# Semaphore counting for the MoE scatter path: staged rows, transposed selection, scatter matmuls and adds into x

A Trainium2 kernel in raw Bass, reviewed for correctness before it was run.

## The reference

~~~python
import jax, jax.numpy as jnp
from jax import lax
import numpy as np
D_MODEL = 1024
BATCH = 1
SEQ = 256
DEPTH = 2
MEM_LEN = 256
ATTN_HEADS = 8
ATTN_WIDTH = D_MODEL // 2
ATTN_HEAD_DIM = ATTN_WIDTH // ATTN_HEADS
POOL_GROUPS = 4
POOL_WIDTH = D_MODEL // 4
POOL_GROUP_DIM = POOL_WIDTH // POOL_GROUPS
POOL_WINDOWS = (2, 4, 8, 16)
CONV_GROUPS = 4
CONV_WIDTH = D_MODEL // 4
CONV_K = 3
MIX_WIDTH = ATTN_WIDTH + POOL_WIDTH + CONV_WIDTH
IN_SPLIT_WIDTHS = (ATTN_WIDTH, ATTN_WIDTH, ATTN_WIDTH, POOL_WIDTH, CONV_WIDTH, CONV_WIDTH, CONV_WIDTH)
IN_PROJ_WIDTH = sum(IN_SPLIT_WIDTHS)
DILATED_BRANCHES = ((128, 1), (512, 4), (2048, 16))
MAX_WINDOW = 2048
Q_BLOCK = 128
NEG_INF = -1e30
REL_BUCKETS = 32
REL_MAX_DIST = 128
XATTN_HEADS = 4
XATTN_HEAD_DIM = 128
XATTN_WIDTH = XATTN_HEADS * XATTN_HEAD_DIM
D_FF_DENSE = 2816
N_EXPERTS = 8
TOP_K = 2
D_FF_EXPERT = 3584
N_DENSE = (DEPTH + 1) // 2
N_MOE = DEPTH // 2
EPS = 1e-6
kernel_name = "hybrid_dilated_pool_conv_moe_trunk"
def rmsnorm(x, g):
    xf = x.astype(jnp.float32)
    xf = xf * lax.rsqrt(jnp.mean(xf * xf, axis=-1, keepdims=True) + EPS)
    return xf.astype(x.dtype) * g
def _t5_causal_bucket(dist):
    max_exact = REL_BUCKETS // 2
    d = np.maximum(dist, 1).astype(np.float32)
    large = max_exact + (np.log(d / max_exact) / np.log(REL_MAX_DIST / max_exact)
                         * (REL_BUCKETS - max_exact)).astype(np.int32)
    large = np.minimum(large, REL_BUCKETS - 1)
    return np.where(dist < max_exact, dist, large).astype(np.int32)
def dilated_attention(q, k, v, rel_bias):
    B, S, H, Dh = q.shape
    scale = Dh ** -0.5
    span = Q_BLOCK + MAX_WINDOW
    k_pad = jnp.pad(k, ((0, 0), (MAX_WINDOW, 0), (0, 0), (0, 0)))
    v_pad = jnp.pad(v, ((0, 0), (MAX_WINDOW, 0), (0, 0), (0, 0)))
    q_loc = np.arange(Q_BLOCK)
    branches = []
    for window, dil in DILATED_BRANCHES:
        offs = dil * np.arange(window // dil + 1)
        idx = q_loc[:, None] + MAX_WINDOW - offs[None, :]
        rel_pos = q_loc[:, None] - offs[None, :]
        bias = rel_bias[_t5_causal_bucket(offs)].T.astype(jnp.float32)
        branches.append((idx, rel_pos, bias))
    def block(i):
        t0 = i * Q_BLOCK
        qb = lax.dynamic_slice_in_dim(q, t0, Q_BLOCK, axis=1)
        kb = lax.dynamic_slice_in_dim(k_pad, t0, span, axis=1)
        vb = lax.dynamic_slice_in_dim(v_pad, t0, span, axis=1)
        outs, lses = [], []
        for idx, rel_pos, bias in branches:
            kg = kb[:, idx]
            vg = vb[:, idx]
            logits = jnp.einsum('bqhd,bqjhd->bhqj', qb, kg).astype(jnp.float32) * scale
            logits = logits + bias[None, :, None, :]
            valid = (t0 + rel_pos) >= 0
            logits = jnp.where(valid[None, None], logits, NEG_INF)
            lse = jax.nn.logsumexp(logits, axis=-1)
            p = jnp.exp(logits - lse[..., None]).astype(vg.dtype)
            outs.append(jnp.einsum('bhqj,bqjhd->bqhd', p, vg))
            lses.append(lse)
        w = jax.nn.softmax(jnp.stack(lses, axis=0), axis=0)
        w = jnp.transpose(w, (0, 1, 3, 2))[..., None].astype(q.dtype)
        return jnp.sum(w * jnp.stack(outs, axis=0), axis=0)
    out = lax.map(block, jnp.arange(S // Q_BLOCK))
    return jnp.transpose(out, (1, 0, 2, 3, 4)).reshape(B, S, H * Dh)
def multiscale_pool(u, pool_w, pool_scale):
    B, S, _ = u.shape
    uf = u.astype(jnp.float32).reshape(B, S, POOL_GROUPS, POOL_GROUP_DIM)
    csum = jnp.cumsum(uf, axis=1)
    count_base = jnp.arange(1, S + 1, dtype=jnp.float32)
    outs = []
    for g, w in enumerate(POOL_WINDOWS):
        c = csum[:, :, g]
        lag = jnp.pad(c, ((0, 0), (w, 0), (0, 0)))[:, :S]
        mean = (c - lag) / jnp.minimum(count_base, float(w))[None, :, None]
        outs.append(mean - uf[:, :, g])
    pooled = jnp.stack(outs, axis=2).astype(u.dtype)
    mixed = jnp.einsum('bsgc,gcd->bsgd', pooled, pool_w).reshape(B, S, POOL_WIDTH)
    return mixed * pool_scale
def gated_short_conv(b_gate, c_gate, h, conv_w):
    u = c_gate * h
    y = conv_w[0] * u
    for tap in range(1, CONV_K):
        y = y + conv_w[tap] * jnp.pad(u, ((0, 0), (tap, 0), (0, 0)))[:, :-tap]
    return b_gate * y
def hybrid_mixer(xn, w_in, conv_w, pool_w, pool_scale, w_out, rel_bias):
    B, S, _ = xn.shape
    proj = xn @ w_in
    split_pts = np.cumsum(IN_SPLIT_WIDTHS)[:-1].tolist()
    q, k, v, u_pool, b_gate, c_gate, h_conv = jnp.split(proj, split_pts, axis=-1)
    heads = lambda t: t.reshape(B, S, ATTN_HEADS, ATTN_HEAD_DIM)
    y_attn = dilated_attention(heads(q), heads(k), heads(v), rel_bias)
    y_pool = multiscale_pool(u_pool, pool_w, pool_scale)
    y_conv = gated_short_conv(b_gate, c_gate, h_conv, conv_w)
    y = jnp.concatenate([y_attn, y_pool, y_conv], axis=-1)
    return y @ w_out
def memory_cross_attention(xn, mem_n, wq, wkv, wo):
    B, S, _ = xn.shape
    M = mem_n.shape[1]
    q = (xn @ wq).reshape(B, S, XATTN_HEADS, XATTN_HEAD_DIM)
    k, v = jnp.split(mem_n @ wkv, 2, axis=-1)
    k = k.reshape(B, M, XATTN_HEADS, XATTN_HEAD_DIM)
    v = v.reshape(B, M, XATTN_HEADS, XATTN_HEAD_DIM)
    logits = jnp.einsum('bshd,bmhd->bhsm', q, k).astype(jnp.float32) * (XATTN_HEAD_DIM ** -0.5)
    p = jax.nn.softmax(logits, axis=-1).astype(v.dtype)
    o = jnp.einsum('bhsm,bmhd->bshd', p, v).reshape(B, S, XATTN_WIDTH)
    return o @ wo
def swiglu(x, w13, w2):
    g, u = jnp.split(x @ w13, 2, axis=-1)
    return (jax.nn.silu(g) * u) @ w2
def moe_swiglu(xn, router_w, w13, w2):
    B, S, D = xn.shape
    xt = xn.reshape(B * S, D)
    logits = (xt @ router_w).astype(jnp.float32)
    top_vals, top_idx = lax.top_k(logits, TOP_K)
    top_p = jax.nn.softmax(top_vals, axis=-1)
    gates = jnp.sum(jax.nn.one_hot(top_idx, N_EXPERTS, dtype=jnp.float32) * top_p[..., None],
                    axis=1).astype(xn.dtype)
    out = jnp.zeros_like(xt)
    for e in range(N_EXPERTS):
        out = out + gates[:, e:e + 1] * swiglu(xt, w13[e], w2[e])
    return out.reshape(B, S, D)
def setup_inputs(seed: int = 0) -> dict:
    key = jax.random.key(seed)
    ks = jax.random.split(key, 24)
    f32 = jnp.float32
    def w(k, shape, fan_in):
        return jax.random.normal(k, shape, f32) * (fan_in ** -0.5)
    def gain(k, shape):
        return 1.0 + 0.02 * jax.random.normal(k, shape, f32)
    return {
        "x": jax.random.normal(ks[0], (BATCH, SEQ, D_MODEL), f32),
        "mem": jax.random.normal(ks[1], (BATCH, MEM_LEN, D_MODEL), f32),
        "rel_bias": 0.5 * jax.random.normal(ks[2], (REL_BUCKETS, ATTN_HEADS), f32),
        "mem_norm_g": gain(ks[3], (D_MODEL,)),
        "mix_norm_g": gain(ks[4], (DEPTH, D_MODEL)),
        "w_in": w(ks[5], (DEPTH, D_MODEL, IN_PROJ_WIDTH), D_MODEL),
        "conv_w": w(ks[6], (DEPTH, CONV_K, CONV_WIDTH), CONV_K),
        "pool_w": w(ks[7], (DEPTH, POOL_GROUPS, POOL_GROUP_DIM, POOL_GROUP_DIM), POOL_GROUP_DIM),
        "pool_scale": gain(ks[8], (DEPTH, POOL_WIDTH)) + 0.1 * jax.random.normal(ks[9], (DEPTH, POOL_WIDTH), f32),
        "w_out": w(ks[10], (DEPTH, MIX_WIDTH, D_MODEL), MIX_WIDTH),
        "xattn_norm_g": gain(ks[11], (DEPTH, D_MODEL)),
        "wq_x": w(ks[12], (DEPTH, D_MODEL, XATTN_WIDTH), D_MODEL),
        "wkv_x": w(ks[13], (DEPTH, D_MODEL, 2 * XATTN_WIDTH), D_MODEL),
        "wo_x": w(ks[14], (DEPTH, XATTN_WIDTH, D_MODEL), XATTN_WIDTH),
        "ffn_norm_g": gain(ks[15], (DEPTH, D_MODEL)),
        "w13_dense": w(ks[16], (N_DENSE, D_MODEL, 2 * D_FF_DENSE), D_MODEL),
        "w2_dense": w(ks[17], (N_DENSE, D_FF_DENSE, D_MODEL), D_FF_DENSE),
        "router_w": w(ks[18], (N_MOE, D_MODEL, N_EXPERTS), D_MODEL),
        "w13_moe": w(ks[19], (N_MOE, N_EXPERTS, D_MODEL, 2 * D_FF_EXPERT), D_MODEL),
        "w2_moe": w(ks[20], (N_MOE, N_EXPERTS, D_FF_EXPERT, D_MODEL), D_FF_EXPERT),
        "final_norm_g": gain(ks[21], (D_MODEL,)),
    }
def reference(x, mem, rel_bias, mem_norm_g, mix_norm_g, w_in, conv_w, pool_w, pool_scale,
              w_out, xattn_norm_g, wq_x, wkv_x, wo_x, ffn_norm_g, w13_dense, w2_dense,
              router_w, w13_moe, w2_moe, final_norm_g):
    mem_n = rmsnorm(mem, mem_norm_g)
    for layer in range(DEPTH):
        x = x + hybrid_mixer(rmsnorm(x, mix_norm_g[layer]), w_in[layer], conv_w[layer],
                             pool_w[layer], pool_scale[layer], w_out[layer], rel_bias)
        x = x + memory_cross_attention(rmsnorm(x, xattn_norm_g[layer]), mem_n,
                                       wq_x[layer], wkv_x[layer], wo_x[layer])
        hn = rmsnorm(x, ffn_norm_g[layer])
        if layer % 2 == 0:
            x = x + swiglu(hn, w13_dense[layer // 2], w2_dense[layer // 2])
        else:
            x = x + moe_swiglu(hn, router_w[layer // 2], w13_moe[layer // 2], w2_moe[layer // 2])
    return rmsnorm(x, final_norm_g)
_drawn_inputs = setup_inputs
def setup_inputs(seed=0):
    import zlib
    import numpy as np
    out = dict(_drawn_inputs(seed))
    spreads = {}
    factors = {'mem_norm_g': 4.799, 'xattn_norm_g': 8.0, 'final_norm_g': 7.555, 'ffn_norm_g': 3.043}
    for name, (base, spread) in spreads.items():
        noise = np.random.default_rng([zlib.crc32(name.encode()), seed]).standard_normal(out[name].shape)
        drawn = base * np.exp(spread * noise) if base else spread * noise
        out[name] = __import__('jax').numpy.asarray(drawn.astype(out[name].dtype))
    for name, factor in factors.items():
        out[name] = (out[name] * factor).astype(out[name].dtype)
    return out
~~~

## The kernel before

This version passed the check below.

Parts that the change does not touch are left out, as marked.

~~~python
from contextlib import ExitStack
import numpy as np
import concourse.bass as bass
from concourse import mybir
F32, F32R, I32, BF16 = mybir.dt.float32, mybir.dt.float32r, mybir.dt.int32, mybir.dt.bfloat16
ACT = mybir.ActivationFunctionType
ALU = mybir.AluOpType
AX = mybir.AxisListType
P = 128
D = 1024
KD = D // P
T = 256
NT = T // P
DEPTH = 2
EPS = 1e-6
HEADS, DH = 8, 64
PAIRS = HEADS // 2
WINDOWS = ((128, 1), (512, 4), (2048, 16))
BUCKETS, MAX_DIST = 32, 128
MASKED = -1e30
XHEADS, XDH = 4, 128
XW = XHEADS * XDH
XSCALE = XDH ** -0.5
IN_W = 2560
FD = 2816
FE = 3584
NE = 8
OVER = 3
ITEMS = NE + OVER
FT = 512
UNIT = 2048
RAW = 6
SPLIT = 3
LAYER_UNITS = 24
DENSE_UNITS = 36
ITEM_UNITS = 6 * (FE // FT)
DENSE_STEPS = FD // FT
ITEM_STEPS = FE // FT
MOE_BASE = DEPTH * LAYER_UNITS + DENSE_UNITS
DVE_LAYER = 52
SKEW_W = 384
# ... lines 42 to 47 left out
def shape_constants():
# ... lines 49 to 65 left out
    less8 = np.tile(np.arange(NE, dtype=np.float32) - NE, (P, NT, 1))
# ... lines 67 to 91 left out
def _build(nc, io, ctx):
    def sb(name, shape, dt=F32):
        return ctx.enter_context(nc.sbuf_tensor(name, shape, dt))
    sems = {}
    def sem(name):
        if name not in sems:
            sems[name] = ctx.enter_context(nc.semaphore(name))
# ... lines 99 to 154 left out
    S = prob[:, 0, 0:NT * P].rearrange("p (t r) -> p t r", t=NT)
    Sg = prob[:, 1, 0:NT * P].rearrange("p (t r) -> p t r", t=NT)
    SgT = probT[:, 0, 0:NT * P].rearrange("p (t r) -> p t r", t=NT)
    bank = [ctx.enter_context(nc.psum_tensor(f"bank{i}", [P, 512], F32)) for i in range(8)]
    skew = nc.dram_tensor("skew", [HEADS, P, SKEW_W], F32, kind="Internal")
# ... lines 160 to 181 left out
    SCATTER = (3, 1, 6, 7)
# ... lines 183 to 185 left out
    def hold(eng, name, count):
        eng.wait_ge(sem(name), count)
        eng.sem_inc(sem("held"), 1)
    @block.sync
    def _(sp):
# ... lines 191 to 299 left out
    def _(act):
# ... lines 301 to 393 left out
            for b in range(2):
                act.activation(qk[:, 0, 2 * b:2 * b + 2, :], bank[4 + b][:, :].rearrange("p (c t) -> p c t", c=2),
                               ACT.Copy).then_inc(sem("xq_sb"), 1)
            for h in range(XHEADS):
                act.wait_ge(sem("xmax"), l * XHEADS + h + 1)
                if h >= 2:
                    act.wait_ge(sem("xprobT_mm"), l * XHEADS + h - 1)
                for t in range(NT):
                    act.activation(prob[:, h % 2, t * T:(t + 1) * T], bank[6 + h % 2][:, t * T:(t + 1) * T], ACT.Exp,
                                   scale=XSCALE, bias=nmx[:, h % 2, t:t + 1],
                                   accum_out=den[:, t, h:h + 1]).then_inc(sem("xexp"), 1)
            for t in range(NT):
                act.wait_ge(sem("xyT_mm"), l * 2 + t + 1)
                act.activation(yT_hi[:, 0:4, t * P:(t + 1) * P], banks4(4 + t), ACT.Copy).then_inc(sem("xyT_hi"), 1)
            for u in range(20, 24):
                hi(st, u, 1024)
            act.preload_act_table_set("natural_log_exp_and_others")
            act.wait_ge(sem("x_ready"), l * 3 + 3)
            norm(l * 3 + 3, x, (4, 5, 6, 7), xT_hi)
            with act.If(l < 1):
                st = Stream(LAYER_UNITS, LAYER_UNITS // RAW)
                act.preload_act_table(ACT.Silu)
                for u in range(4):
                    hi(st, u)
                used(act, st, 3)
                silu_tiles(FT, NT, 2)
                with act.Fori(1, DENSE_STEPS) as j:
                    sj = Stream(LAYER_UNITS + (j - 1) * 6, LAYER_UNITS // RAW + (j - 1))
                    hi(sj, 4)
                    hi(sj, 5)
                    act.wait_ge(sem("hidT_mm"), j)
                    hidT_hi(FT, NT, 2)
                    for u in range(6, 10):
                        hi(sj, u)
                    used(act, sj, 7)
                    silu_tiles(FT, NT, 2)
                e = 4 + 6 * (DENSE_STEPS - 1)
                hi(st, e, 1024)
                hi(st, e + 1, 1024)
                act.wait_ge(sem("hidT_mm"), DENSE_STEPS)
                hidT_hi(FT, NT, 2)
                hi(st, e + 2, 1024)
                hi(st, e + 3, 1024)
                hi(st, e + 4)
                hi(st, e + 5)
                used(act, st, e + 3)
                silu_tiles(FT // 2, NT, 2)
                hi(st, e + 6, 1024)
                act.wait_ge(sem("hidT_mm"), DENSE_STEPS + 1)
                hidT_hi(FT // 2, NT, 2)
                hi(st, e + 7, 1024)
            act.nop()
        act.wait_ge(sem("router_in"), 32)
        act.activation(router_hi[:, :, :], router[:, :, :], ACT.Copy).then_inc(sem("router_hi"), 1)
        act.wait_ge(sem("top_diff"), 1)
        act.activation(top[:, 2, :], top[:, 1, :], ACT.Exp).then_inc(sem("top_exp"), 1)
        act.wait_ge(sem("info_ready"), 1)
        n_items = act.value_load(info[0:1, 0:1], min_val=NE, max_val=ITEMS)
        act.preload_act_table(ACT.Silu)
        def gathered_hi(i):
            for b in range(2):
                act.wait_ge(sem("gather_mm"), i * 2 + b + 1)
                act.activation(xgT_hi[:, 4 * b:4 * b + 4, :], banks4(6 + b), ACT.Copy).then_inc(sem("gather_hi"), 1)
        def rows_out(i):
            act.wait_ge(sem("unit_used"), i * (2 * ITEM_UNITS) + 2 * (MOE_BASE + SPLIT))
            for col in range(2):
                act.activation(y_sb[:, col * 512:(col + 1) * 512], bank[4 + col][:, :], ACT.Copy)\
                    .then_inc(sem("rows_sb"), 1)
        gathered_hi(0)
        MO = DENSE_STEPS + 1
        MT = NT * MO
        with act.Fori(0, ITEMS) as i:
            with act.If(n_items > i):
                st = Stream(i * ITEM_UNITS + MOE_BASE, i * (ITEM_UNITS // RAW) + MOE_BASE // RAW)
                hi(st, 0)
                hi(st, 1)
                with act.If(i > 0):
                    rows_out(i)
                hi(st, 2)
                hi(st, 3)
                used(act, st, 3)
                silu_tiles(FT, 1, 2)
                with act.Fori(1, ITEM_STEPS) as j:
                    sj = Stream(i * ITEM_UNITS + (j - 1) * 6 + MOE_BASE,
                                i * (ITEM_UNITS // RAW) + (j - 1) + MOE_BASE // RAW)
                    hi(sj, 4)
                    hi(sj, 5)
                    act.wait_ge(sem("hidT_mm"), i * ITEM_STEPS + j + MO)
                    hidT_hi(FT, 1, 2)
                    for u in range(6, 10):
                        hi(sj, u)
                    used(act, sj, 7)
                    silu_tiles(FT, 1, 2)
                e = 4 + 6 * (ITEM_STEPS - 1)
                hi(st, e)
                hi(st, e + 1)
                act.wait_ge(sem("hidT_mm"), i * ITEM_STEPS + ITEM_STEPS + MO)
                hidT_hi(FT, 1, 2)
                gathered_hi(i + 1)
            act.nop()
        rows_out(n_items)
        act.preload_act_table_set("natural_log_exp_and_others")
        act.wait_ge(sem("x_final"), 1)
        norm(3 * DEPTH + 1, x, None, None)
    @block.vector
    def _(dve):
        c = Chain(dve, sem("dve_step"))
        def lo(st, u, width=UNIT):
            n = width // 2
            for half in range(2):
                dve.wait_ge(sem("unit_hi"), st.upto(u, half))
                dve.tensor_tensor(w_lo[:, u % SPLIT, half, 0:n], raw[:, u % RAW, half * n:(half + 1) * n],
                                  w_hi[:, u % SPLIT, half, 0:n].bitcast(F32), ALU.subtract)\
                    .then_inc(sem("raw_free"), 1)
        def rest(out, src, hi_part):
            return dve.tensor_tensor(out, src, hi_part.bitcast(F32), ALU.subtract)
        def norm(m, src, banks, dst_hi, dst_lo):
            dve.tensor_tensor_reduce(xn[:, 0, :], src[:, 0, :], src[:, 0, :], 1.0, 0.0, ALU.mult, ALU.add,
                                     ss[:, 0:1]).then_inc(sem("square_dve"), 1)
            dve.wait_ge(sem("square_dve"), m + 1)
            dve.wait_ge(sem("rstd_guess"), m + 1)
            c.step(dve.tensor_scalar(nw[:, 0, :], ss[:, :], 1.0 / D, EPS, ALU.mult, ALU.add))
            c.link(dve.tensor_tensor(nw[:, 1, :], r0[:, :], r0[:, :], ALU.mult))
            c.link(dve.tensor_tensor(nw[:, 2, :], nw[:, 0, :], nw[:, 1, :], ALU.mult))
            c.link(dve.tensor_scalar(nw[:, 1, :], nw[:, 2, :], -0.5, 1.5, ALU.mult, ALU.add))
            c.link(dve.tensor_tensor(rstd[:, :], r0[:, :], nw[:, 1, :], ALU.mult))
            dve.wait_ge(sem("gain_in"), m * 16 + 16)
            for t in range(NT):
                dve.scalar_tensor_tensor(xn[:, t, :], src[:, t, :], rstd[:, t:t + 1], g_row[:, :],
                                         ALU.mult, ALU.mult).then_inc(sem("xn_ready"), 1)
            for i in range(4 if banks else 0):
                t, half = i // 2, i % 2
                dve.wait_ge(sem("xT_hi"), m * 4 + i + 1)
                s = (slice(None), slice(4 * half, 4 * half + 4), slice(t * P, (t + 1) * P))
                rest(dst_lo[s], banks4(banks[i]), dst_hi[s]).then_inc(sem("xT_lo"), 1)
        def add_to_x(st, units, first_bank):
            for col in range(2):
# ... lines 531 to 540 left out
        def hidT_lo(width, tiles, g_bank, his):
            n = width // P
            for t in range(tiles):
                dve.wait_ge(sem("hidT_hi"), his + (t + 1))
                s = (slice(None), slice(0, n), slice(t * P, (t + 1) * P))
                rest(yT_lo[s], banks4(g_bank + t)[:, 0:n, :], yT_hi[s]).then_inc(sem("hidT_lo"), 1)
        dve.sem_inc(sem("raw_free"), 2 * RAW)
        dve.memset(eps_col[:, :], EPS).then_inc(sem("consts"), 1)
        dve.memset(zeros[:, :], 0.0).then_inc(sem("zeros"), 1)
# ... lines 550 to 558 left out
        dve.wait_ge(sem("x_in"), 16)
        dve.sem_inc(sem("x_ready"), 1)
        head = c.n
        with dve.Fori(0, DEPTH) as l:
# ... lines 563 to 576 left out
            A, B = pool_a[:, :, 16:], pool_b[:, :, 16:]
# ... lines 578 to 713 left out
        c.restart(head + DEPTH * DVE_LAYER)
        dve.wait_ge(sem("router_in"), 32)
        dve.wait_ge(sem("router_hi"), 1)
        rest(router_lo[:, :, :], router[:, :, :], router_hi[:, :, :]).then_inc(sem("router_lo"), 1)
        dve.wait_ge(sem("router_mm"), 1)
        def over_experts(ap):
            return ap.unsqueeze(2).broadcast_to([P, NT, NE])
        c.link(dve.tensor_copy(lg[:, :, :], bank[0][:, 0:NT * NE].rearrange("p (t e) -> p t e", t=NT)))
        def pick_first(best, place, out):
            c.link(dve.tensor_reduce(best, lg[:, :, :], AX.X, ALU.max))
            c.link(dve.tensor_tensor(tmp8[:, :, :], lg[:, :, :], over_experts(best), ALU.is_equal))
            c.link(dve.tensor_tensor(tmp8[:, :, :], tmp8[:, :, :], less8[:, :, :], ALU.mult))
            c.link(dve.tensor_reduce(place, tmp8[:, :, :], AX.X, ALU.min))
            c.link(dve.tensor_tensor(out, less8[:, :, :], over_experts(place), ALU.is_equal))
        pick_first(top[:, 0, :], top[:, 3, :], sel1[:, :, :])
        c.link(dve.scalar_tensor_tensor(lg[:, :, :], sel1[:, :, :], -3e38, lg[:, :, :], ALU.mult, ALU.add))
        pick_first(top[:, 4, :], top[:, 5, :], sel2[:, :, :])
        dve.tensor_tensor(top[:, 1, :], top[:, 4, :], top[:, 0, :], ALU.subtract).then_inc(sem("top_diff"), 1)
        dve.tensor_tensor(mask[:, :, :], sel1[:, :, :], sel2[:, :, :], ALU.add).then_inc(sem("mask"), 1)
        dve.wait_ge(sem("top_exp"), 1)
        c.link(dve.tensor_scalar(top[:, 6, :], top[:, 2, :], 1.0, None, ALU.add))
        c.link(dve.reciprocal(top[:, 7, :], top[:, 6, :]))
        c.link(dve.tensor_tensor(top[:, 6, :], top[:, 2, :], top[:, 7, :], ALU.mult))
        c.step(dve.tensor_tensor(sel1[:, :, :], sel1[:, :, :], over_experts(top[:, 7, :]), ALU.mult))
        c.link(dve.tensor_tensor(sel2[:, :, :], sel2[:, :, :], over_experts(top[:, 6, :]), ALU.mult))
        c.link(dve.tensor_tensor(gates[:, :, :], sel1[:, :, :], sel2[:, :, :], ALU.add))
        dve.wait_ge(sem("rank_mm"), 1)
        dve.wait_ge(sem("mask"), 1)
        rank = bank[1][:, 0:NT * NE].rearrange("p (t e) -> p t e", t=NT)
        c.link(dve.scalar_tensor_tensor(tmp8[:, :, :], rank, 1.0, mask[:, :, :], ALU.add, ALU.mult))
        c.link(dve.tensor_scalar(tmp8[:, :, :], tmp8[:, :, :], -1.0, None, ALU.add))
        c.step(dve.tensor_copy(places[:, 0:NE, 0, :].rearrange("p e t -> p t e"), tmp8[:, :, :]))
        c.step(dve.tensor_copy(places[:, 0:NE, 1, :].rearrange("p e t -> p t e"), gates[:, :, :]))
        c.link(dve.tensor_scalar(over[:, :], bank[1][:, 2 * NE:3 * NE], float(P), None, ALU.is_gt))
        c.link(dve.tensor_reduce(first[:, 0:1], over[:, :], AX.X, ALU.add))
        c.link(dve.tensor_scalar(first[:, 0:1], first[:, 0:1], float(NE), None, ALU.add))
        c.link(dve.tensor_scalar(lg[:, :, :], tmp8[:, :, :], -float(P - 1), None, ALU.add))
        for k in range(OVER):
            c.link(dve.tensor_tensor(pick[:, k, :], over[:, :], less8[:, 0, :], ALU.mult))
            c.link(dve.tensor_reduce(first[:, k + 1:k + 2], pick[:, k, :], AX.X, ALU.min))
            c.link(dve.tensor_scalar(pick[:, k, :], less8[:, 0, :], first[:, k + 1:k + 2], None, ALU.is_equal))
            c.link(dve.tensor_tensor(over[:, :], over[:, :], pick[:, k, :], ALU.subtract))
            picked = pick[:, k, :].unsqueeze(1).broadcast_to([P, NT, NE])
            c.link(dve.tensor_tensor(tmp8[:, :, :], lg[:, :, :], picked, ALU.mult))
            c.link(dve.tensor_reduce(top[:, 0, :], tmp8[:, :, :], AX.X, ALU.add))
            c.step(dve.tensor_scalar(places[:, NE + k, 0, :], top[:, 0, :], -1.0, None, ALU.add))
            c.link(dve.tensor_tensor(tmp8[:, :, :], gates[:, :, :], picked, ALU.mult))
            c.link(dve.tensor_reduce(places[:, NE + k, 1, :], tmp8[:, :, :], AX.X, ALU.add))
        c.link(dve.tensor_scalar(first[:, 1:OVER + 1], first[:, 1:OVER + 1], float(NE), float(NE - 1), ALU.add, ALU.min))
        dve.tensor_copy(info[0:1, :], first[0:1, :]).then_inc(sem("info_ready"), 1)
        dve.wait_ge(sem("info_ready"), 1)
        n_items = dve.value_load(info[0:1, 0:1], min_val=NE, max_val=ITEMS)
        def select(out, places_of, with_gate):
            for t in range(NT):
                if with_gate:
                    last = dve.tensor_scalar(out[:, t, :], iota, places_of[:, 0, t:t + 1], places_of[:, 1, t:t + 1],
                                             ALU.is_equal, ALU.mult)
                else:
                    last = dve.tensor_scalar(out[:, t, :], iota, places_of[:, 0, t:t + 1], None, ALU.is_equal)
            return last
        def gathered_lo(i):
            for b in range(2):
                dve.wait_ge(sem("gather_hi"), i * 2 + b + 1)
                rest(xgT_lo[:, 4 * b:4 * b + 4, :], banks4(6 + b), xgT_hi[:, 4 * b:4 * b + 4, :])\
                    .then_inc(sem("gather_lo"), 1)
        def add_rows(i):
            for n in range(4):
                t, s = n // 2, slice(n % 2 * 512, (n % 2 + 1) * 512)
                dve.wait_ge(sem(f"scatter_mm{n}"), i)
                dve.tensor_tensor(x[:, t, s], x[:, t, s], bank[SCATTER[n]][:, :], ALU.add)\
                    .then_inc(sem("scatter_add"), 1)
        dve.wait_ge(sem("dve_step"), head + DEPTH * DVE_LAYER + c.n)
        select(S, places[:, 0, :, :], False).then_inc(sem("select"), 1)
        gathered_lo(0)
        routed = head + DEPTH * DVE_LAYER + c.n
        MO = DENSE_STEPS + 1
        MT = NT * MO
        ITEM_CHAIN = 1
        with dve.Fori(0, ITEMS) as i:
            with dve.If(n_items > i):
                c.restart(i * ITEM_CHAIN + routed)
                st = Stream(i * ITEM_UNITS + MOE_BASE, i * (ITEM_UNITS // RAW) + MOE_BASE // RAW)
                for u in range(3):
                    lo(st, u)
                with dve.If(i > 0):
                    add_rows(i)
                lo(st, 3)
                gate_tiles(FT, 1, i * ITEM_STEPS + MT)
                c.link(dve.tensor_copy(now[:, :, :, :], places[:, bass.ds(i, 2), :, :]))
                select(Sg, now[:, 0, :, :], True).then_inc(sem("select_gated"), 1)
                dve.wait_ge(sem("gather_mm"), i * 2 + 2)
                select(S, now[:, 1, :, :], False).then_inc(sem("select"), 1)
                with dve.Fori(1, ITEM_STEPS) as j:
                    sj = Stream(i * ITEM_UNITS + (j - 1) * 6 + MOE_BASE,
                                i * (ITEM_UNITS // RAW) + (j - 1) + MOE_BASE // RAW)
                    lo(sj, 4)
                    lo(sj, 5)
                    hidT_lo(FT, 1, 2, i * ITEM_STEPS + (j - 1) + MT)
                    for u in range(6, 10):
                        lo(sj, u)
                    gate_tiles(FT, 1, i * ITEM_STEPS + j + MT)
                e = 4 + 6 * (ITEM_STEPS - 1)
                lo(st, e)
                lo(st, e + 1)
                hidT_lo(FT, 1, 2, i * ITEM_STEPS + (ITEM_STEPS - 1) + MT)
                dve.wait_ge(sem("select_mm"), i + 1)
                dve.tensor_copy(SgT[:, :, :], bank[1][:, 0:NT * P].rearrange("p (t r) -> p t r", t=NT))\
                    .then_inc(sem("SgT"), 1)
                gathered_lo(i + 1)
            dve.nop()
        add_rows(n_items)
        hold(dve, "scatter_add", n_items * 4)
        dve.sem_inc(sem("x_final"), 1)
        c.restart(n_items * ITEM_CHAIN + routed)
        norm(3 * DEPTH + 1, x, None, None, None)
    @block.tensor
    def _(pe):
        def passes(out, hi_l, lo_l, hi_r, lo_r, start, stop):
            pe.matmul(out, hi_l, hi_r, start=start, stop=False, skip_group_check=True)
            pe.matmul(out, hi_l, lo_r, start=False, stop=False, skip_group_check=True)
            return pe.matmul(out, lo_l, hi_r, start=False, stop=stop, skip_group_check=True)
        def halves(st, u):
            for half in range(2):
                pe.wait_ge(sem("raw_free"), st.upto(u, half) + 2 * RAW)
                yield half, w_hi[:, u % SPLIT, half, :], w_lo[:, u % SPLIT, half, :]
        def tokens_out(st, u, kn, width, xs, banks, first, last):
            x_hi, x_lo, k_x = xs
            n = kn // 2
            for half, h, lo_ in halves(st, u):
                for t, b in enumerate(banks):
                    for k in range(n):
                        s, r = slice(k * width, (k + 1) * width), slice(t * P, (t + 1) * P)
                        kx = k_x + half * n + k
                        mm = passes(bank[b][:, 0:width], x_hi[:, kx, r], x_lo[:, kx, r], h[:, s], lo_[:, s],
                                    first and half == 0 and k == 0, last and half == 1 and k == n - 1)
                mm.then_inc(sem("unit_used"), 1)
        def features_out(st, u, k0, xs, banks, first, last):
            x_hi, x_lo = xs
            for half, h, lo_ in halves(st, u):
                for cb in range(4):
                    out = bank[banks[cb // 2]][:, (cb % 2) * T:(cb % 2) * T + T]
                    for k in range(2):
                        s, kx = slice(k * 512 + cb * P, k * 512 + (cb + 1) * P), k0 + 2 * half + k
                        mm = passes(out, h[:, s], lo_[:, s], x_hi[:, kx, :], x_lo[:, kx, :],
                                    first and half == 0 and k == 0 and cb % 2 == 0, last and half == 1 and k == 1)
                mm.then_inc(sem("unit_used"), 1)
        def norm(m, banks):
            for t in range(NT):
                pe.wait_ge(sem("xn_ready"), m * NT + t + 1)
                for half in range(2):
                    for k in range(4):
                        a = (4 * half + k) * P
                        mm = pe.transpose(bank[banks[2 * t + half]][:, k * P:(k + 1) * P], xn[:, t, a:a + P], ident)
                    mm.then_inc(sem("xT_mm"), 1)
        pe.sem_inc(sem("unit_used"), 2 * SPLIT)
        pe.wait_ge(sem("mats_in"), 16)
        pe.wait_ge(sem("zeros"), 1)
        pe.wait_ge(sem("table_in"), 32)
        for h in range(HEADS):
            pe.matmul(bank[h][:, 0:SKEW_W], rel[:, h:h + 1].broadcast_to([BUCKETS + 1, P]), table[:, :],
                      start=True, stop=True).then_inc(sem("skew_mm"), 1)
        pe.wait_ge(sem("skew_rows"), HEADS)
        norm(0, (0, 1, 2, 3))
        with pe.Fori(0, DEPTH) as l:
            l1 = l + 1
            st = Stream(l * (LAYER_UNITS + DENSE_UNITS), l * ((LAYER_UNITS + DENSE_UNITS) // RAW))
            xs = (xT_hi, xT_lo)
            pe.wait_ge(sem("xT_lo"), l * 12 + 4)
            norm(l * 3 + 1, (0, 1, 2, 3))
            pe.wait_ge(sem("xT_lo"), l * 12 + 8)
            features_out(st, 0, 0, xs, (4, 5), True, False)
            features_out(st, 1, 4, xs, (4, 5), False, True)
            features_out(st, 2, 0, xs, (6, 7), True, False)
            features_out(st, 3, 4, xs, (6, 7), False, True)
            tokens_out(st, 4, 4, 512, (xT_hi, xT_lo, 0), (0, 1), True, False)
            tokens_out(st, 5, 4, 512, (xT_hi, xT_lo, 4), (0, 1), False, True)
            features_out(st, 6, 0, xs, (2, 3), True, False)
            features_out(st, 7, 4, xs, (2, 3), False, True)
            pe.wait_ge(sem("q_sb"), l1 * 2)
            features_out(st, 8, 0, xs, (4, 5), True, False)
            features_out(st, 9, 4, xs, (4, 5), False, True)
            hold(pe, "params_in", l * 48 + 64)
            hold(pe, "pooled", l1)
            for b in range(2):
                for g in range(2):
                    r = slice(g * 64, g * 64 + 64)
                    mm = pe.matmul(bank[2][r, b * T:(b + 1) * T], pool_w[r, b, :], pooled[r, b, :],
                                   start=True, stop=True)
            mm.then_inc(sem("pool_mm"), 1)
            pe.wait_ge(sem("k_sb"), l1 * 2)
            pe.wait_ge(sem("v_sb"), l1 * 2)
            pe.wait_ge(sem("conv_y"), l1)
            for i in range(HEADS + 2):
                if i < HEADS:
                    h = i
                    if h >= 2:
                        pe.wait_ge(sem("logits"), l * HEADS + h - 1)
                    r = slice((h % 2) * 64, (h % 2) * 64 + 64)
                    pe.matmul(bank[6 + h % 2][:, 0:P], qk[r, 0, h // 2, 0:P], qk[r, 1, h // 2, 0:P],
                              start=True, stop=True)
                    pe.matmul(bank[6 + h % 2][:, P:3 * P], qk[r, 0, h // 2, P:T], qk[r, 1, h // 2, :],
                              start=True, stop=True).then_inc(sem("logits_mm"), 1)
                if 1 <= i <= HEADS:
                    h = i - 1
                    pe.wait_ge(sem("exp"), (l * HEADS + h + 1) * 2)
                    if h >= 2:
                        pe.wait_ge(sem("probT_sb"), l * HEADS + h - 1)
                    for b in range(3):
                        mm = pe.transpose(bank[h % 2][:, b * P:(b + 1) * P], prob[:, h % 2, b * P:(b + 1) * P], ident)
                    mm.then_inc(sem("probT_mm"), 1)
                if i >= 2:
                    h = i - 2
                    pe.wait_ge(sem("probT_sb"), l * HEADS + h + 1)
                    d = slice(h * DH, (h + 1) * DH)
                    pe.matmul(bank[4][:, d], probT[:, h % 2, 0:P], v[:, 0, d], start=True, stop=True)
                    pe.matmul(bank[5][:, d], probT[:, h % 2, P:2 * P], v[:, 0, d], start=True, stop=False)
                    pe.matmul(bank[5][:, d], probT[:, h % 2, 2 * P:3 * P], v[:, 1, d], start=False, stop=True)\
                        .then_inc(sem("pv_mm"), 1)
            pe.wait_ge(sem("logits"), l1 * HEADS)
            for t in range(NT):
                pe.wait_ge(sem("y_tok"), l * 2 + t + 1)
                for k in range(4):
                    mm = pe.transpose(bank[6 + t][:, k * P:(k + 1) * P], y_tok[:, t, k * P:(k + 1) * P], ident)
# ... lines 937 to 1000 left out
                    for k in range(width // P):
                        mm = pe.transpose(bank[2 + t][:, k * P:(k + 1) * P], hid[:, t, k * P:(k + 1) * P], ident)
                mm.then_inc(sem("hidT_mm"), 1)
            def down(st, u, tiles, short=False, last=False):
                for m in range(2):
                    for half, h, lo_ in halves(st, u + m):
                        k = m if short else 2 * m + half
                        for t in range(tiles):
                            r = slice(t * P, (t + 1) * P)
                            for col in ((half,) if short else (0, 1)):
                                s = slice(0, 512) if short else slice(col * 512, (col + 1) * 512)
                                b = bank[4 + (2 * col + t if tiles == 2 else col)]
                                mm = passes(b[:, :], yT_hi[:, k, r], yT_lo[:, k, r], h[:, s], lo_[:, s],
                                            False, last and m == 1 and (short or half == 1))
                        mm.then_inc(sem("unit_used"), 1)
            def clear(banks):
                for b in banks:
                    pe.matmul(bank[b][:, :], zeros[:, 0:P], zeros[:, :], start=True, stop=False, skip_group_check=True)
            with pe.If(l < 1):
                st = Stream(LAYER_UNITS, LAYER_UNITS // RAW)
                clear((4, 5, 6, 7))
                up(st, 0, None, FT, xs, (0, 1))
                up(st, 2, None, FT, xs, (2, 3))
                with pe.Fori(1, DENSE_STEPS) as j:
                    sj = Stream(LAYER_UNITS + (j - 1) * 6, LAYER_UNITS // RAW + (j - 1))
                    pe.wait_ge(sem("hid_ready"), j * NT)
                    up(sj, 4, lambda: turn(FT, NT), FT, xs, (0, 1))
                    pe.wait_ge(sem("hidT_lo"), j * NT)
                    up(sj, 6, None, FT, xs, (2, 3))
                    down(sj, 8, NT)
                e = 4 + 6 * (DENSE_STEPS - 1)
                pe.wait_ge(sem("hid_ready"), DENSE_STEPS * NT)
                up(st, e, lambda: turn(FT, NT), FT // 2, xs, (0, 1))
                pe.wait_ge(sem("hidT_lo"), DENSE_STEPS * NT)
                up(st, e + 2, None, FT // 2, xs, (2, 3))
                down(st, e + 4, NT)
                pe.wait_ge(sem("hid_ready"), (DENSE_STEPS + 1) * NT)
                turn(FT // 2, NT)
                pe.wait_ge(sem("hidT_lo"), (DENSE_STEPS + 1) * NT)
                down(st, e + 6, NT, short=True, last=True)
            pe.nop()
        pe.wait_ge(sem("router_lo"), 1)
        for t in range(NT):
            out, r = bank[0][:, t * NE:(t + 1) * NE], slice(t * P, (t + 1) * P)
            for k in range(KD):
                passes(out, xT_hi[:, k, r], xT_lo[:, k, r], router_hi[:, k, :], router_lo[:, k, :],
                       k == 0, False)
                mm = pe.matmul(out, xT_lo[:, k, r], router_lo[:, k, :], start=False, stop=(k == KD - 1),
                               skip_group_check=True)
        mm.then_inc(sem("router_mm"), 1)
        pe.wait_ge(sem("mask"), 1)
        pe.matmul(bank[1][:, 0:NE], before, mask[:, 0, :], start=True, stop=True)
        pe.matmul(bank[1][:, NE:2 * NE], ones, mask[:, 0, :], start=True, stop=False)
        pe.matmul(bank[1][:, NE:2 * NE], before, mask[:, 1, :], start=False, stop=True)
        pe.matmul(bank[1][:, 2 * NE:3 * NE], ones, mask[:, 0, :], start=True, stop=False)
        pe.matmul(bank[1][:, 2 * NE:3 * NE], ones, mask[:, 1, :], start=False, stop=True).then_inc(sem("rank_mm"), 1)
        pe.wait_ge(sem("info_ready"), 1)
        n_items = pe.value_load(info[0:1, 0:1], min_val=NE, max_val=ITEMS)
        def gather(i):
            pe.wait_ge(sem("select"), i + 1)
            for b in range(2):
                for k in range(4):
                    a = (4 * b + k) * P
                    for t in range(NT):
                        mm = pe.matmul(bank[6 + b][:, k * P:(k + 1) * P], xn[:, t, a:a + P], S[:, t, :],
                                       start=(t == 0), stop=(t == NT - 1))
                mm.then_inc(sem("gather_mm"), 1)
        def scatter(i):
            pe.wait_ge(sem("rows_sb"), i * 2)
            pe.wait_ge(sem("SgT"), i)
            for n in range(4):
                t, col = n // 2, n % 2
                pe.matmul(bank[SCATTER[n]][:, :], SgT[:, t, :], y_sb[:, col * 512:(col + 1) * 512],
                          start=True, stop=True).then_inc(sem(f"scatter_mm{n}"), 1)
        gather(0)
        MO = DENSE_STEPS + 1
        MT = NT * MO
        gs = (xgT_hi, xgT_lo)
        with pe.Fori(0, ITEMS) as i:
            with pe.If(n_items > i):
                st = Stream(i * ITEM_UNITS + MOE_BASE, i * (ITEM_UNITS // RAW) + MOE_BASE // RAW)
                pe.wait_ge(sem("gather_lo"), i * 2 + 2)
                up(st, 0, None, FT, gs, (0,))
                with pe.If(i > 0):
                    scatter(i)
                clear((4, 5))
                up(st, 2, None, FT, gs, (2,))
                with pe.Fori(1, ITEM_STEPS) as j:
                    sj = Stream(i * ITEM_UNITS + (j - 1) * 6 + MOE_BASE,
                                i * (ITEM_UNITS // RAW) + (j - 1) + MOE_BASE // RAW)
                    pe.wait_ge(sem("hid_ready"), i * ITEM_STEPS + j + MT)
                    up(sj, 4, lambda: turn(FT, 1), FT, gs, (0,))
                    pe.wait_ge(sem("hidT_lo"), i * ITEM_STEPS + j + MT)
                    up(sj, 6, None, FT, gs, (2,))
                    down(sj, 8, 1)
                pe.wait_ge(sem("hid_ready"), i * ITEM_STEPS + ITEM_STEPS + MT)
                turn(FT, 1)
                pe.wait_ge(sem("select_gated"), i + 1)
                for t in range(NT):
                    mm = pe.transpose(bank[1][:, t * P:(t + 1) * P], Sg[:, t, :], ident)
                mm.then_inc(sem("select_mm"), 1)
                gather(i + 1)
                pe.wait_ge(sem("hidT_lo"), i * ITEM_STEPS + ITEM_STEPS + MT)
                down(st, 4 + 6 * (ITEM_STEPS - 1), 1, last=True)
            pe.nop()
        pe.wait_ge(sem("gather_lo"), n_items * 2 + 2)
        scatter(n_items)
_INPUTS = ("x", "mem", "rel_bias", "mem_norm_g", "mix_norm_g", "w_in", "conv_w", "pool_w", "pool_scale", "w_out",
           "xattn_norm_g", "wq_x", "wkv_x", "wo_x", "ffn_norm_g", "w13_dense", "w2_dense", "router_w", "w13_moe",
           "w2_moe", "final_norm_g")
def kernel(**inputs):
    import concourse.bacc as bacc
    from concourse.bass_utils import run_bass_kernel_spmd
    nc = bacc.Bacc("TRN2", target_bir_lowering=False, num_devices=1)
    arrays, io = {}, {}
    given = {name: np.ascontiguousarray(inputs[name]) for name in _INPUTS}
    given.update(shape_constants())
    for name, a in given.items():
        arrays[f"in_{name}"] = a
        io[name] = nc.dram_tensor(f"in_{name}", a.shape, mybir.dt.from_np(a.dtype), kind="ExternalInput").ap()
    io["out"] = nc.dram_tensor("out", (1, T, D), F32, kind="ExternalOutput").ap()
    build(nc, io)
    r = run_bass_kernel_spmd(nc, [arrays], core_ids=[0])
    return r.results[0]["out"]
~~~

## The change

The change gathers the four per-output scatter semaphores into a single `scatter_mm`, so the vector engine waits on one running count of four matmuls per item. It also starts `rows_sb`, `SgT` and `scatter_mm` one full item ahead, each raised by the engine that later produces it. Every wait on the three is shifted by the same amount. The scatter stage then uses the primed-counter style that the kernel already has for `raw_free` and `unit_used`, and three semaphores are saved.

~~~diff
--- before.py
+++ after.py
@@ -458,8 +458,9 @@
             act.wait_ge(sem("unit_used"), i * (2 * ITEM_UNITS) + 2 * (MOE_BASE + SPLIT))
             for col in range(2):
                 act.activation(y_sb[:, col * 512:(col + 1) * 512], bank[4 + col][:, :], ACT.Copy)\
                     .then_inc(sem("rows_sb"), 1)
+        act.sem_inc(sem("rows_sb"), 2)
         gathered_hi(0)
         MO = DENSE_STEPS + 1
         MT = NT * MO
         with act.Fori(0, ITEMS) as i:
@@ -778,13 +779,14 @@
                     .then_inc(sem("gather_lo"), 1)
         def add_rows(i):
             for n in range(4):
                 t, s = n // 2, slice(n % 2 * 512, (n % 2 + 1) * 512)
-                dve.wait_ge(sem(f"scatter_mm{n}"), i)
+                dve.wait_ge(sem("scatter_mm"), i * 4 + n + 1)
                 dve.tensor_tensor(x[:, t, s], x[:, t, s], bank[SCATTER[n]][:, :], ALU.add)\
                     .then_inc(sem("scatter_add"), 1)
         dve.wait_ge(sem("dve_step"), head + DEPTH * DVE_LAYER + c.n)
         select(S, places[:, 0, :, :], False).then_inc(sem("select"), 1)
+        dve.sem_inc(sem("SgT"), 1)
         gathered_lo(0)
         routed = head + DEPTH * DVE_LAYER + c.n
         MO = DENSE_STEPS + 1
         MT = NT * MO
@@ -864,8 +866,9 @@
                     for k in range(4):
                         a = (4 * half + k) * P
                         mm = pe.transpose(bank[banks[2 * t + half]][:, k * P:(k + 1) * P], xn[:, t, a:a + P], ident)
                     mm.then_inc(sem("xT_mm"), 1)
+        pe.sem_inc(sem("scatter_mm"), 4)
         pe.sem_inc(sem("unit_used"), 2 * SPLIT)
         pe.wait_ge(sem("mats_in"), 16)
         pe.wait_ge(sem("zeros"), 1)
         pe.wait_ge(sem("table_in"), 32)
@@ -1065,14 +1068,14 @@
                         mm = pe.matmul(bank[6 + b][:, k * P:(k + 1) * P], xn[:, t, a:a + P], S[:, t, :],
                                        start=(t == 0), stop=(t == NT - 1))
                 mm.then_inc(sem("gather_mm"), 1)
         def scatter(i):
-            pe.wait_ge(sem("rows_sb"), i * 2)
-            pe.wait_ge(sem("SgT"), i)
+            pe.wait_ge(sem("rows_sb"), i * 2 + 2)
+            pe.wait_ge(sem("SgT"), i + 1)
             for n in range(4):
                 t, col = n // 2, n % 2
                 pe.matmul(bank[SCATTER[n]][:, :], SgT[:, t, :], y_sb[:, col * 512:(col + 1) * 512],
-                          start=True, stop=True).then_inc(sem(f"scatter_mm{n}"), 1)
+                          start=True, stop=True).then_inc(sem("scatter_mm"), 1)
         gather(0)
         MO = DENSE_STEPS + 1
         MT = NT * MO
         gs = (xgT_hi, xgT_lo)
~~~

## The check

The check is the build for the chip, then a run in the instruction-level simulator with its race detector on. The run must end, and the outputs must be finite and agree with the reference within bounds. The ways it can end:

A. it passes
B. a data race: two accesses to the same memory (SBUF, PSUM or DRAM) that nothing orders, a PSUM bank conflict among them
C. a semaphore race: a wait that different increments can meet, or an increment or clear that is not ordered with a wait and can change what the wait sees
D. deadlock or hang: instructions wait on each other for ever, whether the build finds the cycle, the simulator stops, or the run times out
E. NaN or inf turns up in an output or on the way
F. wrong values: finite, but they differ from the reference by more than the check allows
G. a read of memory that was never written or still holds another tile's data, or an access out of bounds
H. the build refuses the kernel: no space, an operand or instruction that the hardware rules do not allow, or a check of the builder such as low-precision accumulation
I. the chip stops the program with an error

## The review, before the run

**scatter_mm (PE produces, DVE waits).**
- `pe.sem_inc(sem("scatter_mm"), 4)` runs once, at the head of the PE program.
- `scatter(i)` runs for i = 1 to n_items-1 under `pe.If(i > 0)`, and once more as `scatter(n_items)`.
- After matmul n of call i the value is 4 + 4(i-1) + n + 1 = 4i + n + 1, which is exactly `i * 4 + n + 1`.
- For i = 1 the waits are 5, 6, 7, 8. The primed 4 meets none of them, so DVE cannot read a bank early.
- With n_items = 8 the last wait is 36 and the final count is 4 + 32 = 36. With 11 items both are 48.

**Sharing one semaphore across n.** This would be unsafe only if matmul n+1 could count before matmul n. Per the Trainium skill's "TensorE: Matmul & The Clock Gate", matmuls start and complete in program order. All increments come from PE, and the loops over n match on both sides. `gather_mm` and `skew_mm` already use cumulative counts this way.

**rows_sb (ACT produces, PE waits).** `act.sem_inc(sem("rows_sb"), 2)` runs once before the item loop. `rows_out(i)` adds 2, so the value after it is 2i + 2, equal to `i * 2 + 2`. After `rows_out(i-1)` the value is only 2i, so PE cannot pass with stale `y_sb`.

**SgT (DVE produces, PE waits).** The priming is 1, and each item adds 1 after copying bank 1 out. When item i-1 is done the value is i + 1, equal to the wait `i + 1`. Without that copy it is i, so the wait holds.

**Priming against later increments.** Each `sem_inc` comes earlier in program order on the engine that makes all later increments of that semaphore. No second engine raises any of the three. The sequencer may run the `SgT` increment before the preceding `select` finishes. That is harmless, because the lowest PE wait on it is 2, which needs the real copy. `pe.sem_inc(sem("unit_used"), 2 * SPLIT)` and `dve.sem_inc(sem("raw_free"), 2 * RAW)` already use this form in the passing version.

**Buffer reuse, unchanged in strength.**
- `y_sb`: `rows_out(i)` waits on `unit_used` through every unit of item i-1. PE issued `scatter(i-1)` before the later units of that item.
- `SgT`: the copy in item i waits for `select_mm` at i + 1, which PE raises after `scatter(i)`.
- Banks 6 and 7: `gather(i + 1)` waits for `select`, which DVE raises after `add_rows(i)`.
- Bank 1: the `Sg` transposes wait for `select_gated`, also after `add_rows(i)`.
- Bank 3: the next `scatter` needs the `SgT` copy, which follows `add_rows(i)` on DVE.
- Before the last scatter, PE waits for `gather_lo` at `n_items * 2 + 2`, so banks 6 and 7 have been read.

**Deadlock.** At item i, ACT does `hi` 0 and 1 and then `rows_out(i)`. PE does `up(st, 0, ...)` and then `scatter(i)`. DVE does `lo` 0 to 2 and then `add_rows(i)`. The order of instructions is untouched, and each shifted wait has a matching shifted supply. No new edge exists.

**Build.** The waits become register expressions such as `i * 4 + n + 1`, the same form as `i * 2 + b + 1` in `gathered_lo`. `n_items * 2 + 2` is already used with a loaded value. Three semaphores fewer are taken. `x_final` still follows the hold on `scatter_add` at `n_items * 4`, which is not primed and needs no shift.

**Shapes, dtypes, numerics.** No operand, bank or arithmetic changes. `SCATTER[n]` is indexed alike by writer and reader.

**Least trusted place.** The merged `scatter_mm` deserves the least trust, because its primed 4 must not stand in for real matmuls, and a leftover wait on an old name in an omitted line would hang. The counts close the first worry, and every visible user was renamed.

Chances: A 90, B 2, C 3, D 3, E 0, F 1, G 0, H 1, I 0.

Forecast: A

## The result

The version passed the check.

## Which parts matter

Each of these was run through the same check:

- the change without its part at lines 782 to 782 (from `dve.wait_ge(sem(f"scatter_mm{n}"), i)`) of the kernel before: deadlocked ("DeadlockException: Deadlock detected! / simulate(): machine quiescent with 22 timeline(s) still parked — deadlock: /   core 0 I-1518: parked on SemWait { wait: SyncWait { sync_type: semaphore, id: 131, ant_name: Some("unit_used"), wait_mode: sem_ge_reg, wait_value: None, wait_reg: Some("Activation_tmp_1515") }, receive_overhead_ns: 8 }")
- the change without its part at lines 1069 to 1070 (from `pe.wait_ge(sem("rows_sb"), i * 2)`) of the kernel before: failed with a data race ("RaceCondition: Single-core race (core 0) / READ(qk) without proper synchronization with prior op WRITE(qk) which is Activation instruction #438, but this READ is only synchronized with Activation instructions through #437. / Prior Instruction I-1493 : ACT Activation wait:S[unit_used]>=R[Activation_tmp_1490] out=[dt.float32@qk_set+1024:[[2048, 128], [1, 512]]] in=[dt.float32@bank4_set:[[512, 128], [1, 512]], 0, 1, 0] func=ActivationFunctionType.Copy  update:S[rows_sb]++1")
- the change without its part at lines 1074 to 1074 (from `start=True, stop=True).then_inc(sem(f"scatter_mm{n}"), 1)`) of the kernel before: deadlocked ("DeadlockException: Deadlock detected! / simulate(): machine quiescent with 19 timeline(s) still parked — deadlock: /   core 0 I-1518: parked on SemWait { wait: SyncWait { sync_type: semaphore, id: 131, ant_name: Some("unit_used"), wait_mode: sem_ge_reg, wait_value: None, wait_reg: Some("Activation_tmp_1515") }, receive_overhead_ns: 8 }")

## Why

The change shifts three counters and all their waits by one item. The priming and the waits must therefore agree exactly: too little priming stops the kernel, and an unshifted wait lets a reader through early. One run with a part left out shows an unshifted wait; the other two show a half-renamed semaphore; too little priming was not run.

**`scatter_mm`, PE to DVE.** PE primes the count with `pe.sem_inc(sem("scatter_mm"), 4)`. `scatter(i)` runs for i = 1 to `n_items`: in the loop under `pe.If(i > 0)`, then once more after it. Matmul n of call i brings the count to 4 + 4(i-1) + n + 1 = 4i + n + 1, which is what `dve.wait_ge(sem("scatter_mm"), i * 4 + n + 1)` asks for. The first wait is 5, so the primed 4 cannot meet it.

One shared name is enough because PE issues the four matmuls in the order n = 0 to 3. The Trainium skill's PSUM page says matmuls complete in program order.

**Both ends of that semaphore must move together.** Take item 1 in code order.
- DVE does `lo` for units 0 to 2, then `add_rows(1)`, and only then `lo(st, 3)`.
- PE does `up(st, 0, ...)`, then `scatter(1)`, then `up(st, 2, ...)`.
- With the old wait kept, DVE waits on a `scatter_mm0` that no instruction raises.
- With the old increment kept, `scatter_mm` stays at 4 and DVE waits for 5.

Either way DVE never reaches `lo(st, 3)`. The `raw_free` counts that PE needs in `halves` stop, so `unit_used` stops as well. Both runs deadlocked, and both reports list an Activation wait on `unit_used`. That wait is downstream; the broken pair is between DVE and PE.

**`rows_sb` and `SgT`, into PE.** ACT primes `rows_sb` with 2 and `rows_out(i)` adds 2. The count is 2i before call i and 2i + 2 after it, so `pe.wait_ge(sem("rows_sb"), i * 2 + 2)` needs both copies of that call. DVE primes `SgT` with 1. Before item i-1's copy the count is i, and after it i + 1, which is the new wait.

With the old waits kept and the priming in place, `scatter(1)` asks for `rows_sb` at 2 and `SgT` at 1. Priming alone meets both. That run failed with a race: a read of `qk` memory not ordered after an Activation copy from `bank4_set` that updates `rows_sb`. That copy is the `col` = 0 copy of `rows_out`, so the memory read is `y_sb`.

**Priming order.** Each `sem_inc` stands ahead of all other increments of its semaphore, on the engine that makes them. The lowest waits on `scatter_mm`, `rows_sb` and `SgT` are 5, 4 and 2, above the priming of 4, 2 and 1, so a priming increment alone releases no wait.

**Buffer reuse.** Apart from the three added `sem_inc` lines, the order of instructions on each engine is unchanged. The guards on `y_sb`, `SgT` and the scatter banks demand the same events as before. `scatter_add` was never primed, and its hold at `n_items * 4` still fits.

**Not settled.** The two waits in `scatter` were left out together, so the `SgT` half was not run alone. Leaving out any of the three `sem_inc` lines was not run; by the counts, each would leave its wait one item short for ever. The printed material does not give the value of `n_items`. By the counts the argument holds for 8 to 11.

## On a chip

The pass does not show chip timing: a run on a chip would have to confirm that no two engines touch the same quadrant of a PSUM bank at once. The Trainium skill's "PSUM — Partial Sum Buffer" says such a collision raises an error there, and that an increment attached to the matmul itself fires on completion, which is the form `scatter` uses. No chip run is shown.

## The review in hindsight

The forecast was right. The step that decided it was the count of each semaphore before and after each call. For `rows_sb` the review wrote "After `rows_out(i-1)` the value is only 2i, so PE cannot pass with stale `y_sb`". The run that kept the old waits failed with a race on a read of the memory that `rows_out` writes.

For `scatter_mm` it noted that the waits for i = 1 are 5 to 8 and that "The primed 4 meets none of them". The run that kept the old increment fits this: by the counts DVE is not let through by the priming, and the kernel deadlocked.

Its remaining worry, a leftover wait on an old name, was well placed: the run with the old DVE wait kept deadlocked. The passing run closes it for the lines left out above.

## What to carry to other kernels

When a counter is primed ahead, write the value before and after each producer call and compare it with every wait. Check that each wait equals the value just after the last increment it needs, which may fall inside a call, as with the four matmuls here.
A wait that is not shifted with the priming can be met too early; here the simulator reported it as a data race on the buffer it guarded.
When several semaphores are merged into one, check that producer and consumer both use the new name and that it is raised in the order the waits expect. A half-renamed pair can deadlock, as both did here, and the report may name a wait on another engine far downstream.
